# A change to a kernel

A Trainium2 kernel in Tile for eight cores. Each change is traced through the code before it is run; then its result is given, and at the end why.

## The inputs

From the reference program:

~~~python
D_MODEL = 1024
BATCH = 1
SEQ = 512
DEPTH = 1
EPS = 1e-5
GLA_HEADS = 4
GLA_DK = 128
GLA_DV = 256
GLA_RANK = 16
GLA_TAU = 16.0
GLA_CHUNK = 64
GLA_QK_DIM = GLA_HEADS * GLA_DK
GLA_V_DIM = GLA_HEADS * GLA_DV
SSD_DINNER = 2 * D_MODEL
SSD_HEADDIM = 64
SSD_HEADS = SSD_DINNER // SSD_HEADDIM
SSD_GROUPS = 4
SSD_HPG = SSD_HEADS // SSD_GROUPS
SSD_STATE = 128
SSD_CONV = 4
SSD_CONV_PAD = (1, 2)
SSD_CHUNK = 64
SSD_BC_DIM = SSD_GROUPS * SSD_STATE
SSD_CONV_DIM = SSD_DINNER + 2 * SSD_BC_DIM
N_EXPERTS = 32
TOP_K = 4
D_FF = D_MODEL
SWIGLU_LIMIT = 7.0
SWIGLU_ALPHA = 1.702
MOE_BLOCK = 128
IN_WIDTHS = (GLA_QK_DIM, GLA_QK_DIM, GLA_V_DIM, GLA_V_DIM, GLA_RANK, GLA_RANK,
             SSD_DINNER, SSD_CONV_DIM, 2 * SSD_HEADS, D_MODEL, D_MODEL)
D_IN_PROJ = sum(IN_WIDTHS)
kernel_name = 'hybrid_gla_ssd_moe_block'
_drawn_inputs = setup_float32
def setup_float32(seed: int = 0) -> dict:
    key = jax.random.key(0)
    ks = iter(jax.random.split(key, 32))
    nrm = lambda shape, scale: jax.random.normal(next(ks), shape, jnp.float32) * scale
    gain = lambda shape: 1.0 + nrm(shape, 0.02)
    L = DEPTH
    u = jax.random.uniform(next(ks), (2, L, SSD_HEADS), jnp.float32)
    dt0 = jnp.exp(u * (math.log(0.1) - math.log(0.001)) + math.log(0.001))
    dt_bias = dt0 + jnp.log(-jnp.expm1(-dt0))
    a_log = jnp.log(jax.random.uniform(next(ks), (2, L, SSD_HEADS), jnp.float32, 1.0, 16.0))
    return {
        'x': nrm((BATCH, SEQ, D_MODEL), 1.0),
        'norm_mix_g': gain((L, D_MODEL)),
        'w_in': nrm((L, D_MODEL, D_IN_PROJ), D_MODEL ** -0.5),
        'gla_fw2_f': nrm((L, GLA_RANK, GLA_QK_DIM), GLA_RANK ** -0.5),
        'gla_fb_f': nrm((L, GLA_QK_DIM), 0.1),
        'gla_fw2_b': nrm((L, GLA_RANK, GLA_QK_DIM), GLA_RANK ** -0.5),
        'gla_fb_b': nrm((L, GLA_QK_DIM), 0.1),
        'gla_norm_g': gain((L, GLA_DV)),
        'conv_w': nrm((L, SSD_CONV, SSD_CONV_DIM), SSD_CONV ** -0.5),
        'conv_b': nrm((L, SSD_CONV_DIM), 0.02),
        'dt_bias_f': dt_bias[0],
        'dt_bias_b': dt_bias[1],
        'a_log_f': a_log[0],
        'a_log_b': a_log[1],
        'ssd_d': 1.0 + nrm((L, SSD_HEADS), 0.1),
        'ssd_norm_g': gain((L, SSD_DINNER)),
        'w_up_gla': nrm((L, GLA_V_DIM, D_MODEL), GLA_V_DIM ** -0.5),
        'w_up_ssd': nrm((L, SSD_DINNER, D_MODEL), SSD_DINNER ** -0.5),
        'w_out': nrm((L, D_MODEL, D_MODEL), D_MODEL ** -0.5),
        'norm_ffn_g': gain((L, D_MODEL)),
        'w_router': nrm((L, D_MODEL, N_EXPERTS), D_MODEL ** -0.5),
        'b_router': nrm((L, N_EXPERTS), 0.01),
        'w1': nrm((L, N_EXPERTS, D_MODEL, 2 * D_FF), D_MODEL ** -0.5),
        'b1': nrm((L, N_EXPERTS, 2 * D_FF), 0.01),
        'w2': nrm((L, N_EXPERTS, D_FF, D_MODEL), D_FF ** -0.5),
        'b2': nrm((L, N_EXPERTS, D_MODEL), 0.01),
        'norm_final_g': gain((D_MODEL,)),
    }
def setup_float32(seed=0):
    import zlib
    import numpy as np
    out = dict(_drawn_inputs(seed))
    spreads = {}
    factors = {'gla_norm_g': 2.956, 'b1': 8.0, 'b2': 8.0, 'norm_final_g': 2.845}
    for name, (base, spread) in spreads.items():
        noise = np.random.default_rng([zlib.crc32(name.encode()), seed]).standard_normal(out[name].shape)
        drawn = base * np.exp(spread * noise) if base else spread * noise
        out[name] = jnp.asarray(drawn.astype(out[name].dtype))
    for name, factor in factors.items():
        out[name] = (out[name] * factor).astype(out[name].dtype)
    return out
def setup_inputs():
    return {k: jnp.asarray(v).astype(jnp.bfloat16) for k, v in setup_float32(0).items()}
~~~

## The kernel

This version passes the check below. Parts that the changes do not touch are left out, as marked.

~~~python
import numpy as np
import ml_dtypes
import concourse.bass as bass
from concourse import mybir
ACT = mybir.ActivationFunctionType
ALU = mybir.AluOpType
BF = mybir.dt.bfloat16
F32 = mybir.dt.float32
HF = mybir.dt.float16
EPS = 1e-5
EXT = 16384
CAP = 128
GROUPS = [list(range(8))]
C8 = ("core_a", "core_b", "hbm")
C4 = ("core_a", "core_b")
def input_shard_spec():
    return {
        "gla_fw2_f": (None, None, C4),
        "gla_fw2_b": (None, None, C4),
        "gla_fb_f": (None, C4),
        "gla_fb_b": (None, C4),
        "dt_bias_f": (None, C8),
        "dt_bias_b": (None, C8),
        "a_log_f": (None, C8),
        "a_log_b": (None, C8),
        "ssd_d": (None, C8),
        "w1": (None, C8, None, None),
        "b1": (None, C8, None),
        "w2": (None, C8, None, None),
    }
def _consts():
    j = np.arange(128)[:, None]
    i = np.arange(128)[None, :]
    bf = ml_dtypes.bfloat16
    sel = np.zeros((128, 8, 128), np.float32)
    for r in range(8):
        sel[32 + r, r] = 1
        sel[64 + r, r] = 1
    cb = np.concatenate(
        [
            np.eye(128),
            np.where(i >= j, 0.0, -30000.0),
            np.where(i <= j, 0.0, -30000.0),
            (i >= j).astype(np.float32),
            (i <= j).astype(np.float32),
            (j < i).astype(np.float32),
            np.ones((128, 128)),
            np.broadcast_to(np.arange(1, 129, dtype=np.float32)[None], (128, 128)),
            sel.reshape(128, 1024),
        ],
        axis=1,
    ).astype(bf)
    cf = np.zeros((128, 128 + 32 + 8), np.float32)
    cf[:, :128] = np.eye(128)
    for r in range(8):
        cf[32 + r, 128 + r * 4 : 128 + r * 4 + 4] = 1
    cf[32:36, 160] = 1
    cf[36:40, 160] = -1
    cf[36:40, 161] = 1
    cf[32:36, 162] = 1
    cf[:, 163] = -0.5
    return np.ascontiguousarray(cb), cf
def kernel(tc, ins, outs):
    nc = tc.nc
    out = outs[0]
    v, s, g, pe = nc.vector, nc.scalar, nc.gpsimd, nc.tensor
    pid = nc.partition_id()
    hd = pid // 2
    pidv = nc.vector.partition_id()
    cb_np, cf_np = _consts()
    cb_d = nc.inline_tensor(cb_np, name="cbf")
    cf_d = nc.inline_tensor(cf_np, name="cf32")
    ih_d = nc.inline_tensor(np.eye(128, dtype=np.float16), name="idh")
    import contextlib
    st = contextlib.ExitStack()
    with st:
        cp = st.enter_context(tc.sbuf_pool(name="cp", bufs=1))
        mixst = contextlib.ExitStack()
        ov = st.enter_context(tc.sbuf_pool(name="ov", bufs=1))
        ps = st.enter_context(tc.psum_pool(name="ps", bufs=8))
        def pst(shape=(128, 512), dt=F32):
            return ps.tile(list(shape), dt, tag="ps", name="ps")
        def after(later, earlier):
            tc.add_manual_dep(later.ins, earlier.ins.name, mybir.DependencyInfo(mybir.DependencyClass.NoSync, mybir.DependencyReason.DATA), reason="issue order")
        class Reg:
            def __init__(self, base, size):
                self.cur, self.end = base, base + size
            def tile(self, shape, dt, name, **kw):
                n = int(np.prod(shape[1:])) * (4 if dt == F32 else 2)
                o = self.cur
                self.cur = o + (n + 31) // 32 * 32
                assert self.cur <= self.end, (name, self.cur, self.end)
                return ov.tile(shape, dt, name=name, offset=o)
            def ring(self, shape, dt, name, bufs):
                return [self.tile(shape, dt, name + str(i)) for i in range(bufs)]
        SL = 16384
        def slot(i, n=1):
            return Reg(i * SL, n * SL)
        chunks = []
        for e in range(4):
            for nm, src in (
                ("a", ins["w1"][0, e, :, 0:1024]),
                ("b", ins["w1"][0, e, :, 1024:2048]),
                ("c", ins["w2"][0, e, :, :]),
            ):
                chunks.append((e, nm, src.rearrange("(k p) c -> p k c", p=128)))
        wt = {}
        def load_chunk(i, sl, gate=None):
            e, nm, src = chunks[i]
            t = slot(sl).tile([128, 8, 1024], BF, name="wc%d" % i)
            if gate is not None:
                g.tensor_copy(out=t[0:1, 0:8:4, 0:1], in_=gate)
            for hh in range(2):
                nc.sync.dma_start(out=t[:, hh * 4 : hh * 4 + 4, :], in_=src[:, hh * 4 : hh * 4 + 4, :])
            wt[e, nm] = t
        cb = cp.tile([128, 2048], BF, name="cb")
        cf = cp.tile([128, 168], F32, name="cf")
        identh = cp.tile([128, 128], HF, name="identh")
        nhalf = cp.tile([128, 4], F32, name="nhalf")
        g.memset(nhalf[:], -0.5)
        ncap = cp.tile([128, 1], F32, name="ncap")
        g.memset(ncap[:], -float(CAP))
        epsc = cp.tile([128, 1], F32, name="epsc")
        g.memset(epsc[:], EPS)
        rA = slot(2)
        x_sb = rA.tile([128, 4, 1024], BF, name="x_sb")
        xn = rA.tile([128, 4, 1024], HF, name="xn")
        rW = slot(3, 2)
        rX = slot(5)
        rS = slot(6)
        ap = Reg(7 * SL, 4 * SL + EXT)
        nc.scalar.dma_start(out=identh[:], in_=ih_d[:, :])
        for t in range(4):
            (nc.sync if t % 2 == 0 else nc.scalar).dma_start(out=x_sb[:, t, :], in_=ins["x"][0, t * 128 : (t + 1) * 128, :])
        win = ins["w_in"]
        w_ld = rW.tile([128, 8, 40], BF, name="w_ld")
        nc.sync.dma_start(out=w_ld[:, :, 0:32], in_=win[0, :, 3072:3104].rearrange("(kt p) c -> p kt c", p=128))
        nc.sync.dma_start(out=w_ld[:, :, 32:36], in_=win[0, :, bass.ds(8224 + pid * 4, 4)].rearrange("(kt p) c -> p kt c", p=128))
        nc.sync.dma_start(out=w_ld[:, :, 36:40], in_=win[0, :, bass.ds(8256 + pid * 4, 4)].rearrange("(kt p) c -> p kt c", p=128))
        colb = cp.tile([128, 80], BF, name="colb")
        cols = cp.tile([128, 80], F32, name="cols")
        g.memset(colb[:], 0.0)
        cpos = [0]
        def col(src, n=1, parts=slice(0, 128), at=None):
            o = cpos[0] if at is None else at
            if at is None:
                cpos[0] += n
            g.dma_start(out=colb[parts, o : o + n], in_=src)
            return cols[:, o : o + n]
        p1 = lambda a: a.rearrange("(p o) -> p o", o=1)
        gmix = col(ins["norm_mix_g"][0].rearrange("(k p) -> p k", p=128), 8)
        i_g8 = v.tensor_copy(out=cols[:, 0:8], in_=colb[:, 0:8])
        def rsq(dst, src, n, eps, parts=128):
            v.tensor_scalar(out=dst, in0=src, scalar1=n, scalar2=eps, op0=ALU.mult, op1=ALU.add)
            w = dst.shape[-1]
            g.tensor_tensor(out=dst, in0=dst, in1=nhalf[0:parts, 0:w], op=ALU.pow)
        ss = ap.tile([128, 4], F32, name="ss")
        rstd = ap.tile([128, 4], F32, name="rstd")
        xnT = rX.tile([128, 8, 512], HF, name="xnT")
        junk = rW.tile([128, 1024], BF, name="junk")
        junk2 = rW.tile([128, 1024], BF, name="junk2")
        s.preload_act_table_set("natural_log_exp_and_others")
        for t in range(4):
            if t % 2 == 0:
                s.activation(out=junk[:], in_=x_sb[:, t, :], func=ACT.Square, accum_out=ss[:, t : t + 1])
            else:
                i_sq = v.scalar_tensor_tensor(out=junk2[:], in0=x_sb[:, t, :], scalar=1.0, in1=x_sb[:, t, :], op0=ALU.mult, op1=ALU.mult, accum_out=ss[:, t : t + 1])
            s.activation(out=rstd[:, t : t + 1], in_=ss[:, t : t + 1], func=ACT.Ln, scale=1.0 / 1024, bias=epsc[:, 0:1])
            s.activation(out=rstd[:, t : t + 1], in_=rstd[:, t : t + 1], func=ACT.Exp, scale=-0.5)
            i_xn = v.tensor_scalar(out=xn[:, t, :], in0=x_sb[:, t, :], scalar1=rstd[:, t : t + 1], scalar2=None, op0=ALU.mult)
        after(i_g8, i_xn)
        for k in range(8):
            p_ = pst((128, 512), HF)
            for t in range(4):
                pe.transpose(p_[:, t * 128 : (t + 1) * 128], xn[:, t, k * 128 : (k + 1) * 128], identh[:])
            if k % 2 == 0:
                i_xt = v.tensor_scalar(out=xnT[:, k, :], in0=p_[:], scalar1=gmix[:, k : k + 1], scalar2=None, op0=ALU.mult)
            else:
                s.activation(out=xnT[:, k, :], in_=p_[:], func=ACT.Copy, scale=gmix[:, k : k + 1])
        o_ = cpos[0]
        col(p1(ins["dt_bias_f"][0]), 1, slice(32, 36), o_)
        col(p1(ins["dt_bias_b"][0]), 1, slice(36, 40), o_)
        col(p1(ins["a_log_f"][0]), 1, slice(32, 36), o_ + 1)
        col(p1(ins["a_log_b"][0]), 1, slice(36, 40), o_ + 1)
        dts = cols[:, o_ : o_ + 2]
        cpos[0] += 2
        fbf = col(p1(ins["gla_fb_f"][0]))
        fbb = col(p1(ins["gla_fb_b"][0]))
        fw2 = cp.tile([32, 2, 128], BF, name="fw2")
        v.memset(fw2[:], 0.0)
        g.dma_start(out=fw2[0:16, 0, :], in_=ins["gla_fw2_f"][0])
        g.dma_start(out=fw2[16:32, 1, :], in_=ins["gla_fw2_b"][0])
        nc.scalar.dma_start(out=cf[:], in_=cf_d[:, :])
        nc.scalar.dma_start(out=cb[:], in_=cb_d[:, :])
        ident = cb[:, 0:128]
        negf, negb = cb[:, 128:256], cb[:, 256:384]
        maskf, maskb = cb[:, 384:512], cb[:, 512:640]
        upper, ones = cb[:, 640:768], cb[:, 768:896]
        iota1 = cb[:, 896:1024]
        sel = cb[:, 1024:2048].rearrange("p (r m) -> p r m", r=8)
        identf = cf[:, 0:128]
        def load_w(name, off, n):
            t = rW.tile([128, 8, n], BF, name=name)
            nc.sync.dma_start(out=t[:], in_=win[0, :, bass.ds(off, n)].rearrange("(kt p) c -> p kt c", p=128))
            return t
# ... lines 206 to 215 left out
        after(v.tensor_copy(out=cols[:, 8:12], in_=colb[:, 8:12]), i_xt)
# ... lines 217 to 223 left out
        cbx = cp.tile([1, 256], BF, name="cbx")
# ... lines 225 to 234 left out
        wr_b = cp.tile([128, 8, 32], BF, name="wr_b")
        g.dma_start(out=wr_b[:], in_=ins["w_router"][0].rearrange("(k p) c -> p k c", p=128))
        br_bc = cp.tile([64, 32], BF, name="br_bc")
        g.dma_start(out=br_bc[:], in_=ins["b_router"][0:1, :].partition_broadcast(64))
        x_own = cp.tile([64, 1024], BF, name="x_own")
        for q in range(4):
            g.dma_start(out=x_own[q * 16 : (q + 1) * 16, :], in_=ins["x"][0, bass.ds(pid * 16 + q * 128, 16), :])
        b2_sb = cp.tile([32, 1024], BF, name="b2_sb")
# ... lines 243 to 246 left out
        def projT(w, c0=0, n=128):
            p_ = pst()
            for k in range(8):
                pe.matmul(p_[0:n, :], lhsT=w[:, k, c0 : c0 + n], rhs=xnT[:, k, :], start=(k == 0), stop=(k == 7))
            return p_
        with tc.manual_schedule(engines={mybir.EngineType.PE}):
            p_ld = projT(w_ld, 0, 40)
            lrT = ap.tile([32, 512], HF, name="lrT")
            v.tensor_copy(out=lrT[:], in_=p_ld[0:32, :])
            R8 = slice(32, 40)
            ea = ap.tile([128, 1], F32, name="ea")
            s.activation(out=ea[R8, :], in_=dts[R8, 1:2], func=ACT.Exp)
            rw = rS.tile([128, 7, 512], F32, name="rw")
            LA, A_, B_, T1, T2, T3, DT = range(7)
            PC, T4 = T1, T2
            tinyc = ap.tile([128, 1], F32, name="tinyc")
            g.memset(tinyc[:], 1e-18)
            onec = ap.tile([128, 1], F32, name="onec")
            v.memset(onec[:], 1.0)
            def R(k):
                return rw[R8, k, :]
# ... lines 268 to 278 left out
            PA = ap.tile([128, 512], BF, name="PA")
            PB = ap.tile([128, 512], BF, name="PB")
# ... lines 281 to 291 left out
            rf = ap.tile([128, 12], F32, name="rf")
# ... lines 293 to 298 left out
            bd = ap.tile([128, 8, 4], F32, name="bd")
# ... lines 300 to 303 left out
            def silu2(dst, p_):
                th = th_r[thc[0] % 2]
                thc[0] += 1
                w = p_.shape[-1]
                acts.append(s.activation(out=th[:, 0:w], in_=p_, func=ACT.Tanh, scale=0.5))
                v.scalar_tensor_tensor(out=dst, in0=th[:, 0:w], scalar=1.0, in1=p_, op0=ALU.add, op1=ALU.mult)
            q_ps = projT(w_q)
            qT = ap.tile([128, 512], HF, name="qT")
            s.activation(out=qT[:], in_=q_ps[:], func=ACT.Copy, scale=128.0 ** -0.5)
            k_ps = projT(w_k)
            kT = ap.tile([128, 512], HF, name="kT")
            v.tensor_copy(out=kT[:], in_=k_ps[:])
            gw = rX.tile([128, 4, 512], F32, name="gw")
            bc_ = ap.tile([128, 2, 2, 8], F32, name="bc_")
# ... lines 318 to 337 left out
            xp = ap.tile([128, 4, 516], HF, name="xp")
            dg = ap.tile([128, 4, 4, 128], BF, name="dg")
# ... lines 340 to 354 left out
            v_sb = ap.tile([128, 4, 128], HF, name="v_sb")
            v.tensor_copy(out=v_sb[:].rearrange("p t c -> p (t c)"), in_=v_ps[:])
            pl = cp.tile([128, 4, 512], HF, name="pl")
# ... lines 358 to 363 left out
            onesf = ap.tile([128, 128], F32, name="onesf")
            v.memset(onesf[:], 1.0)
            pe.matmul(p_r[:, 0:32], lhsT=onesf[R8, :], rhs=bd[R8].rearrange("p r i -> p (r i)"), start=True, stop=True)
            arefB = ap.tile([128, 8, 4], F32, name="arefB")
# ... lines 368 to 373 left out
            alT = ap.tile([128, 4, 8], F32, name="alT")
            beT = ap.tile([128, 4, 4, 8], F32, name="beT")
# ... lines 376 to 387 left out
            zs = ap.tile([128, 4, 256], HF, name="zs")
# ... lines 389 to 395 left out
            w_us = slot(3, 2).tile([128, 16, 1024], BF, name="w_us")
            w_ug = slot(5).tile([128, 8, 1024], BF, name="w_ug")
            w_o = slot(6).tile([128, 8, 1024], BF, name="w_o")
# ... lines 399 to 405 left out
            BC = ap.tile([128, 2, 512], HF, name="BC")
            xb_ = ap.tile([128, 512], F32, name="xb_")
# ... lines 408 to 413 left out
            xs2 = ap.tile([128, 4, 256], HF, name="xs2")
# ... lines 415 to 438 left out
            CBs = ap.tile([128, 4, 512], HF, name="CBs")
# ... lines 440 to 446 left out
            ld = ap.tile([128, 2, 512], F32, name="ld")
            rG = Reg(ap.cur, 10752)
            qd = ap.tile([128, 2, 512], BF, name="qd")
            kd = ap.tile([128, 2, 512], BF, name="kd")
            qo = ap.tile([128, 2, 3, 128], HF, name="qo")
            ko = ap.tile([128, 2, 768], HF, name="ko")
            kofs = {}
            for d in range(2):
                L = cum[d]
# ... lines 456 to 463 left out
                for n in range(3):
                    I = n + 1 if d == 0 else n
# ... lines 466 to 475 left out
            xbt = ap.tile([128, 2, 6, 256], BF, name="xbt")
            xofs = {}
            for d in range(2):
                off = 0
                for n in range(3):
                    I = n + 1 if d == 0 else n
# ... lines 482 to 491 left out
            Dx = ap.tile([128, 4, 4, 64], BF, name="Dx")
            dbf = ap.tile([128, 4], F32, name="dbf")
# ... lines 494 to 496 left out
            Wd = rC.tile([128, 4, 512], BF, name="Wd")
# ... lines 498 to 501 left out
            y1_r = rC.ring([128, 256], F32, "y1", 2)
            y2h = rC.tile([128, 4, 256], HF, name="y2h")
            for I in range(4):
                yd = pst((128, 256))
                for h in range(4):
                    pe.matmul(yd[:, h * 64 : (h + 1) * 64], lhsT=Wd[:, h, I * 128 : (I + 1) * 128], rhs=xs2[:, I, h * 64 : (h + 1) * 64], start=(h == 0), stop=False)
                yo = pst()
                ds_ = [d for d in range(2) if (I > 0 if d == 0 else I < 3)]
                for d in ds_:
                    lo, hi = (0, I) if d == 0 else (I + 1, 4)
                    for J in range(lo, hi):
                        pe.matmul(yo[:, d * 256 : (d + 1) * 256], lhsT=CBs[:, J, I * 128 : (I + 1) * 128], rhs=xbt[:, d, xofs[d, I] + J, :], start=(J == lo), stop=(J == hi - 1))
                ya, y1 = ya_r[I % 2], y1_r[I % 2]
                pe.matmul(yd[:], lhsT=ident, rhs=Dx[:, I].rearrange("p h c -> p (h c)"), start=False, stop=True)
                d0, d1 = ds_[0], ds_[-1] + 1
                v.tensor_tensor(
                    out=ya[:, d0:d1],
                    in0=yo[:, d0 * 256 : d1 * 256].rearrange("p (d h c) -> p d h c", d=d1 - d0, h=4),
                    in1=alT[:, I, d0 * 4 : d1 * 4].rearrange("p (d h) -> p d h", h=4).unsqueeze(3).to_broadcast([128, d1 - d0, 4, 64]),
                    op=ALU.mult,
                )
                fl = lambda d: ya[:, d].rearrange("p h c -> p (h c)")
                if len(ds_) == 2:
                    g.tensor_tensor(out=fl(0), in0=fl(0), in1=fl(1), op=ALU.add)
                v.tensor_tensor(out=y1[:], in0=yd[:], in1=fl(d0), op=ALU.add)
                v.tensor_tensor(out=y2h[:, I, :], in0=y1[:], in1=zs[:, I, :], op=ALU.mult)
            xoT = cp.tile([128, 512], BF, name="xoT")
            p_ = pst((128, 512), BF)
            for k in range(8):
                pe.transpose(p_[:, k * 64 : (k + 1) * 64], x_own[:, k * 128 : (k + 1) * 128], ident[0:64, 0:64])
            v.tensor_copy(out=xoT[:], in_=p_[:])
            b1r = cp.tile([64, 128], BF, name="b1r")
            g.dma_start(out=b1r[:], in_=ins["b1"][0].rearrange("e (f p) -> (e f) p", p=128))
            b1c = cp.tile([128, 4, 16], F32, name="b1c")
            p_ = pst((128, 512), BF)
            pe.transpose(p_[:, 0:64], b1r[:], ident[0:64, 0:64])
            v.tensor_copy(out=b1c[:].rearrange("p e f -> p (e f)"), in_=p_[:, 0:64])
            v.tensor_scalar(out=b1c[:, :, 8:16], in0=b1c[:, :, 8:16], scalar1=1.0, scalar2=None, op0=ALU.add)
            wr = cp.tile([128, 8, 32], F32, name="wr")
            after(v.tensor_tensor(out=wr[:], in0=wr_b[:], in1=gfn.unsqueeze(2).to_broadcast([128, 8, 32]), op=ALU.mult), i_dt)
            yT = cp.tile([128, 2, 512], HF, name="yT")
            for c in range(2):
                p_ = pst((128, 512), HF)
                for I in range(4):
                    pe.transpose(p_[:, I * 128 : (I + 1) * 128], y2h[:, I, c * 128 : (c + 1) * 128], identh[:])
                if c == 0:
                    s.copy(out=yT[:, c, :], in_=p_[:])
                else:
                    v.tensor_copy(out=yT[:, c, :], in_=p_[:])
            yx = cp.tile([128, 8, 2, 64], HF, name="yx")
            with tc.collective(replica_groups=GROUPS, shared_outs=[yx[:]], sems=1) as cc:
                inc = 0
                for c in range(2):
                    inc += cc.remote_dma_broadcast_einops(yx[:, :, c, :], yT[:, c, :], remote_sem=cc.sems[0], rearrange="R P (q S p) -> S P R (q p)", sizes=dict(q=4, p=16))
                cc.wait_inc(cc.sems[0], inc, acquire=[yx[:]])
            S_sb = ap.tile([128, 4, 512], HF, name="S_sb")
            df = [pst(), pst()]
            for d in range(2):
                for I in range(4):
                    bl = slice(I * 128, (I + 1) * 128)
                    pe.matmul(df[d][:, bl], lhsT=kd[:, d, bl], rhs=qd[:, d, bl], start=True, stop=True)
            dm = ap.tile([128, 2, 512], HF, name="dm")
            for d, m in ((0, maskf), (1, maskb)):
                v.tensor_tensor(out=r4(dm[:, d]), in0=r4(df[d][:]), in1=m.unsqueeze(1).to_broadcast([128, 4, 128]), op=ALU.mult)
            for J in range(4):
                p_ = pst()
                for I in range(4):
                    bl = slice(I * 128, (I + 1) * 128)
                    if I == J:
                        continue
                    d = 0 if I > J else 1
                    n = I - 1 if d == 0 else I
                    o = kofs[d, I] + J * 128
                    pe.matmul(p_[:, bl], lhsT=ko[:, d, o : o + 128], rhs=qo[:, d, n, :], start=True, stop=True)
                if J > 0:
                    s.copy(out=S_sb[:, J, 0 : J * 128], in_=p_[:, 0 : J * 128])
                if J < 3:
                    v.tensor_copy(out=S_sb[:, J, (J + 1) * 128 :], in_=p_[:, (J + 1) * 128 :])
                bl = slice(J * 128, (J + 1) * 128)
                v.tensor_tensor(out=S_sb[:, J, bl], in0=dm[:, 0, bl], in1=dm[:, 1, bl], op=ALU.add)
            o_ps = pst()
            for J in range(4):
                pe.matmul(o_ps[:], lhsT=v_sb[:, J, :], rhs=S_sb[:, J, :], start=(J == 0), stop=(J == 3))
            s.copy(out=pl[:, 3, :], in_=o_ps[:])
            plx = cp.tile([128, 8, 4, 64], HF, name="plx")
            with tc.collective(replica_groups=GROUPS, shared_outs=[plx[:]], sems=1) as cc:
                inc = 0
                for c in range(4):
                    inc += cc.remote_dma_broadcast_einops(plx[:, :, c, :], pl[:, c, :], remote_sem=cc.sems[0], rearrange="R P (q S p) -> S P R (q p)", sizes=dict(q=4, p=16))
                cc.wait_inc(cc.sems[0], inc, acquire=[plx[:]])
        bp = Reg(8 * SL, 3 * SL + EXT)
        bq = Reg(10 * SL, SL + EXT)
        def norm_rst(sq, n, scale, name):
            p_ = pst()
            for i in range(n):
                pe.matmul(p_[:, 0:256], lhsT=ones, rhs=sq[:, :, i, :], start=(i == 0), stop=(i == n - 1))
            r_ = rG.tile([128, 256], F32, name=name)
            i_ = s.activation(out=r_[:], in_=p_[:, 0:256], func=ACT.Ln, scale=scale, bias=epsc[:, 0:1])
            after(i_, i_pl)
            s.activation(out=r_[:], in_=r_[:], func=ACT.Exp, scale=-0.5)
            return r_
        i_pl = s.preload_act_table_set("natural_log_exp_and_others")
        for a_ in acts + [i_es, i_tn]:
            after(i_pl, a_)
        sqy = bq.tile([128, 1024], BF, name="sqy")
        s.activation(out=sqy[:], in_=yx[:].rearrange("p r c t -> p (r c t)"), func=ACT.Square)
        rsy = norm_rst(sqy[:].rearrange("p (g h t) -> p g h t", g=4, h=4), 4, 0.25 / 512, "rsy")
        yg = bq.tile([128, 16, 64], F32, name="yg")
        yg16 = bq.tile([128, 16, 64], HF, name="yg16")
        v.tensor_tensor(out=yg[:], in0=yx[:].rearrange("p r c t -> p (r c) t"), in1=sng.unsqueeze(2).to_broadcast([128, 16, 64]), op=ALU.mult)
        v.tensor_tensor(out=yg16[:].rearrange("p (g h) t -> p g h t", h=4), in0=yg[:].rearrange("p (g h) t -> p g h t", h=4), in1=rsy[:].rearrange("p (g t) -> p g t", g=4).unsqueeze(2).to_broadcast([128, 4, 4, 64]), op=ALU.mult)
        load_chunk(3, 7, gate=yx[0:1, 0, 0:2, 0:1])
        pp = pst()
        for m in range(8):
            for k in range(16):
                pe.matmul(pp[:, m * 64 : (m + 1) * 64], lhsT=w_us[:, k, m * 128 : (m + 1) * 128], rhs=yg16[:, k, :], start=(k == 0), stop=(k == 15))
        sqo = rG.tile([128, 512], BF, name="sqo")
        o_in = plx[:, :, 3, :]
        g8 = lambda a: a.rearrange("p (r t) -> p r t", r=8)
        s.activation(out=g8(sqo[:]), in_=o_in, func=ACT.Square)
        rso = norm_rst(sqo[:].rearrange("p (g h t) -> p g h t", g=4, h=2), 2, 1.0 / 256, "rso")
        og = rG.tile([128, 8, 64], F32, name="og")
        og16 = rG.tile([128, 8, 64], HF, name="og16")
        v.tensor_tensor(out=og[:], in0=o_in, in1=plx[:, :, 2, :], op=ALU.mult)
        v.tensor_tensor(out=og[:].rearrange("p (g h) t -> p g h t", h=2), in0=og[:].rearrange("p (g h) t -> p g h t", h=2), in1=gng.unsqueeze(1).unsqueeze(3).to_broadcast([128, 4, 2, 64]), op=ALU.mult)
        v.tensor_tensor(out=og16[:].rearrange("p (g h) t -> p g h t", h=2), in0=og[:].rearrange("p (g h) t -> p g h t", h=2), in1=rso[:].rearrange("p (g t) -> p g t", g=4).unsqueeze(2).to_broadcast([128, 4, 2, 64]), op=ALU.mult)
        pg = pst()
        for m in range(8):
            for k in range(8):
                pe.matmul(pg[:, m * 64 : (m + 1) * 64], lhsT=w_ug[:, k, m * 128 : (m + 1) * 128], rhs=og16[:, k, :], start=(k == 0), stop=(k == 7))
        m1 = rG.tile([128, 8, 64], F32, name="m1")
        v.scalar_tensor_tensor(out=m1[:], in0=plx[:, :, 0, :], scalar=1.0, in1=g8(pg[:]), op0=ALU.add, op1=ALU.mult)
        m2 = bq.tile([128, 8, 64], F32, name="m2")
        mx = bp.tile([128, 8, 64], HF, name="mx")
        v.scalar_tensor_tensor(out=m2[:], in0=plx[:, :, 1, :], scalar=1.0, in1=g8(pp[:]), op0=ALU.add, op1=ALU.mult)
        v.tensor_tensor(out=mx[:], in0=m1[:], in1=m2[:], op=ALU.add)
        load_chunk(4, 3, gate=yg16[0:1, 0:2, 0:1])
        load_chunk(5, 4, gate=mx[0:1, 0:2, 0:1])
        gfin_bc = bp.tile([64, 1024], BF, name="gfin_bc")
        g.dma_start(out=gfin_bc[:], in_=ins["norm_final_g"][:].rearrange("(o d) -> o d", o=1).partition_broadcast(64))
        p_h = pst()
        for m in range(8):
            for k in range(8):
                pe.matmul(p_h[:, m * 64 : (m + 1) * 64], lhsT=w_o[:, k, m * 128 : (m + 1) * 128], rhs=mx[:, k, :], start=(k == 0), stop=(k == 7))
        hT = bq.tile([128, 8, 64], F32, name="hT")
        hTf = hT[:].rearrange("p k t -> p (k t)")
        v.scalar_tensor_tensor(out=hTf, in0=p_h[:], scalar=0.5, in1=xoT[:], op0=ALU.mult, op1=ALU.add)
        sqh = bq.tile([128, 8, 64], BF, name="sqh")
        s.activation(out=sqh[:].rearrange("p k t -> p (k t)"), in_=hTf, func=ACT.Square)
        p_t = [pst(), pst()]
        for k in range(8):
            pe.transpose(p_t[k // 4][0:64, (k % 4) * 128 : (k % 4) * 128 + 128], hT[:, k, :], identf)
        p_l = pst()
        for k in range(8):
            pe.matmul(p_l[0:64, 32:33], lhsT=sqh[:, k, :], rhs=ones[:, 0:1], start=(k == 0), stop=(k == 7))
        for k in range(8):
            pe.matmul(p_l[0:64, 0:32], lhsT=hT[:, k, :], rhs=wr[:, k, :], start=(k == 0), stop=(k == 7))
        hs = bp.tile([64, 8], F32, name="hs")
        s.activation(out=hs[:, 0:1], in_=p_l[0:64, 32:33], func=ACT.Ln, scale=1.0 / 1024, bias=epsc[0:64, 0:1])
        s.activation(out=hs[:, 1:2], in_=hs[:, 0:1], func=ACT.Exp, scale=-0.5)
        pay = bp.tile([64, 1024], HF, name="pay")
        s.activation(out=pay[:, 0:512], in_=p_t[0][0:64, :], func=ACT.Copy, scale=hs[:, 1:2])
        v.tensor_scalar(out=pay[:, 512:1024], in0=p_t[1][0:64, :], scalar1=hs[:, 1:2], scalar2=None, op0=ALU.mult)
        lg = bq.tile([64, 32], F32, name="lg")
        v.scalar_tensor_tensor(out=lg[:], in0=p_l[0:64, 0:32], scalar=hs[:, 1:2], in1=br_bc[:], op0=ALU.mult, op1=ALU.add)
        m8 = bp.tile([64, 8], F32, name="m8")
        v.max(out=m8[:], in_=lg[:])
        nmx = bp.tile([64, 1], F32, name="nmx")
        v.tensor_scalar(out=nmx[:], in0=m8[:, 0:1], scalar1=-1.0, scalar2=None, op0=ALU.mult)
        el = bq.tile([64, 32], F32, name="el")
        s.activation(out=el[:], in_=lg[:], func=ACT.Exp, bias=nmx[:, 0:1])
        v.scalar_tensor_tensor(out=el[:], in0=lg[:], scalar=m8[:, 3:4], in1=el[:], op0=ALU.is_ge, op1=ALU.mult, accum_out=hs[:, 2:3])
        v.reciprocal(out=hs[:, 3:4], in_=hs[:, 2:3])
        payg = bp.tile([64, 32], HF, name="payg")
        v.tensor_scalar(out=payg[:], in0=el[:], scalar1=hs[:, 3:4], scalar2=None, op0=ALU.mult)
        rE = Reg(bp.cur, 8192)
        ev = bp.tile([128, 4, 1024], HF, name="ev")
        eg = bp.tile([128, 4, 32], HF, name="eg")
        with tc.collective(replica_groups=GROUPS, shared_outs=[ev[:], eg[:]], sems=2) as cc:
            inc = cc.remote_dma_broadcast_einops(ev[:], pay[:], remote_sem=cc.sems[0], repeat="R (q p) f -> S (R p) q f", sizes=dict(q=4))
            inc2 = cc.remote_dma_broadcast_einops(eg[:], payg[:], remote_sem=cc.sems[1], repeat="R (q p) f -> S (R p) q f", sizes=dict(q=4))
            cc.wait_inc(cc.sems[1], inc2, acquire=[eg[:]])
            cc.wait_inc(cc.sems[0], inc, acquire=[ev[:]])
        h = bp.tile([64, 1024], F32, name="h")
        s.copy(out=h[:, 0:512], in_=p_t[0][0:64, :])
        v.tensor_copy(out=h[:, 512:1024], in_=p_t[1][0:64, :])
        p_ = pst((128, 512), HF)
        pe.transpose(p_[0:32, 0:64], payg[:], identh[0:64, 0:64])
        gT = bp.tile([32, 64], HF, name="gT")
        s.copy(out=gT[:], in_=p_[0:32, 0:64])
        Gl = bp.tile([128, 4, 4], HF, name="Gl")
        v.tensor_copy(out=Gl[:], in_=eg[:, :, bass.ds(pidv * 4, 4)])
        M = bp.tile([128, 4, 4], HF, name="M")
        v.tensor_scalar(out=M[:], in0=Gl[:], scalar1=0.0, scalar2=None, op0=ALU.is_gt)
        load_chunk(6, 5, gate=M[0:1, 0:2, 0:1])
        load_chunk(7, 6, gate=M[0:1, 0:2, 0:1])
        p_p = pst()
        Mf = M[:].rearrange("p q e -> p (q e)")
        pe.matmul(p_p[:, 0:16], lhsT=upper, rhs=Mf, start=True, stop=False)
        for q in range(3):
            pe.matmul(p_p[:, (q + 1) * 4 : 16], lhsT=ones, rhs=M[:, q : q + 1, :].to_broadcast([128, 3 - q, 4]), start=False, stop=(q == 2))
        pm = bp.tile([128, 16], F32, name="pm")
        v.scalar_tensor_tensor(out=pm[:], in0=p_p[:, 0:16], scalar=1.0, in1=Mf, op0=ALU.add, op1=ALU.mult)
        P = bp.tile([128, 4, 4, 128], HF, name="P")
        xg = bp.tile([128, 8, 512], HF, name="xg")
        gs = bp.tile([128, 4], F32, name="gs")
        PT = bp.tile([128, 4, 512], HF, name="PT")
        act_r = bp.ring([128, 8, 128], HF, "act", 2)
        gt_r = bp.ring([128, 512], F32, "gt", 2)
        ln_r = bp.ring([128, 512], HF, "ln", 2)
        tht_r = bp.ring([128, 512], HF, "tht", 2)
        Yg = bp.tile([128, 4, 1024], HF, name="Yg")
        def dispatch():
            for q in range(4):
                for e in range(4):
                    v.tensor_scalar(out=P[:, q, e, :], in0=iota1, scalar1=pm[:, q * 4 + e : q * 4 + e + 1], scalar2=None, op0=ALU.is_equal)
            p_x = [pst() for _ in range(8)]
            for q in range(4):
                for k in range(8):
                    pe.matmul(p_x[k][:], lhsT=ev[:, q, k * 128 : (k + 1) * 128], rhs=P[:, q].rearrange("p e s -> p (e s)"), start=(q == 0), stop=(q == 3))
            for k in range(8):
                if k % 2 == 0:
                    v.tensor_scalar(out=xg[:, k, :], in0=p_x[k][:], scalar1=gfn[:, k : k + 1], scalar2=None, op0=ALU.mult)
                else:
                    s.activation(out=xg[:, k, :], in_=p_x[k][:], func=ACT.Copy, scale=gfn[:, k : k + 1])
            p_g = pst()
            for e in range(4):
                for q in range(4):
                    pe.matmul(p_g[:, e : e + 1], lhsT=P[:, q, e, :], rhs=Gl[:, q, e : e + 1], start=(q == 0), stop=(q == 3))
            v.tensor_scalar(out=gs[:], in0=p_g[:, 0:4], scalar1=0.5, scalar2=None, op0=ALU.mult)
            for e in range(4):
                p_ = pst((128, 512), HF)
                for q in range(4):
                    pe.transpose(p_[:, q * 128 : (q + 1) * 128], P[:, q, e, :], identh[:])
                s.copy(out=PT[:, e, :], in_=p_[:])
        def expert(e, wa, wb, wc):
            act = act_r[e % 2]
            for m in range(2):
                pgt, pln = pst(), pst()
                for w, p_ in ((wa, pgt), (wb, pln)):
                    for f in range(4):
                        c = (m * 4 + f) * 128
                        for k in range(8):
                            pe.matmul(p_[:, f * 128 : (f + 1) * 128], lhsT=w[:, k, c : c + 128], rhs=xg[:, k, e * 128 : (e + 1) * 128], start=(k == 0), stop=(k == 7))
                gt, ln, th = gt_r[m], ln_r[m], tht_r[m]
                for f in range(4):
                    fb = slice(f * 128, (f + 1) * 128)
                    v.tensor_scalar(out=gt[:, fb], in0=pgt[:, fb], scalar1=b1c[:, e, m * 4 + f : m * 4 + f + 1], scalar2=7.0, op0=ALU.add, op1=ALU.min)
                s.activation(out=th[:], in_=gt[:], func=ACT.Tanh, scale=0.851)
                for f in range(4):
                    fb = slice(f * 128, (f + 1) * 128)
                    v.tensor_scalar(out=ln[:, fb], in0=pln[:, fb], scalar1=b1c[:, e, 8 + m * 4 + f : 9 + m * 4 + f], scalar2=8.0, op0=ALU.add, op1=ALU.min)
                v.scalar_tensor_tensor(out=gt[:], in0=th[:], scalar=1.0, in1=gt[:], op0=ALU.add, op1=ALU.mult)
                v.scalar_tensor_tensor(out=act[:, m * 4 : m * 4 + 4, :].rearrange("p f s -> p (f s)"), in0=ln[:], scalar=-6.0, in1=gt[:], op0=ALU.max, op1=ALU.mult)
            for n in range(2):
                p_ = pst()
                for f in range(8):
                    pe.matmul(p_[:], lhsT=act[:, f, :], rhs=wc[:, f, n * 512 : (n + 1) * 512], start=(f == 0), stop=(f == 7))
                s.activation(out=Yg[:, e, n * 512 : (n + 1) * 512], in_=p_[:], func=ACT.Copy, scale=gs[:, e : e + 1])
        def combine(n, q):
            p_ = pst()
            for e in range(4):
                pe.matmul(p_[:], lhsT=PT[:, e, q * 128 : (q + 1) * 128], rhs=Yg[:, e, n * 512 : (n + 1) * 512], start=(e == 0), stop=(e == 3))
            return p_
        Ma = bq.tile([128, 4, 32], HF, name="Ma")
        g.tensor_scalar(out=Ma[:], in0=eg[:], scalar1=0.0, scalar2=None, op0=ALU.is_gt)
        p_c = pst()
        for q in range(4):
            pe.matmul(p_c[:, 0:32], lhsT=ones, rhs=Ma[:, q, :], start=(q == 0), stop=(q == 3))
        cnt = bp.tile([128, 33], F32, name="cnt")
        cnti = bp.tile([128, 2], mybir.dt.int32, name="cnti")
        s.activation(out=cnt[:, 0:32], in_=p_c[:, 0:32], func=ACT.Relu, bias=ncap[:, 0:1], accum_out=cnt[:, 32:33])
        s.copy(out=cnti[:, 0:1], in_=cnt[:, 32:33])
        dispatch()
        for e in range(4):
            expert(e, wt[e, "a"], wt[e, "b"], wt[e, "c"])
            if e == 0:
                load_chunk(8, 0)
                load_chunk(9, 1)
                load_chunk(10, 2)
            if e == 1:
                load_chunk(11, 7)
        p_b = [pst(), pst()]
        h2 = h
        for n in range(2):
            nb = slice(n * 512, (n + 1) * 512)
            pe.matmul(p_b[n][0:64, :], lhsT=gT[:], rhs=b2_sb[:, nb], start=True, stop=True)
            v.tensor_tensor(out=h2[:, nb], in0=p_b[n][0:64, :], in1=h[:, nb], op=ALU.add)
        tail = Reg(3 * SL, 3 * SL)
        part = [tail.tile([128, 4, 512], HF, "part%d" % n) for n in range(2)]
        rv = [tail.tile([64, 512], HF, "rv%d" % n) for n in range(2)]
        fin = [tail.tile([64, 512], F32, "fin%d" % n) for n in range(2)]
        fg = [tail.tile([64, 512], F32, "fg%d" % n) for n in range(2)]
        fo = [tail.tile([64, 512], BF, "fo%d" % n) for n in range(2)]
        jk = [tail.tile([64, 512], BF, "jkk%d" % n) for n in range(2)]
        fall = [tail.tile([128, 4, 512], BF, "fall%d" % n) for n in range(2)]
        for n in range(2):
            for q in range(4):
                p_ = combine(n, q)
                if q % 2 == 0:
                    v.tensor_copy(out=part[n][:, q, :], in_=p_[:])
                else:
                    s.copy(out=part[n][:, q, :], in_=p_[:])
        def reduce_scatter(dst, src, n):
            with tc.collective(replica_groups=GROUPS, shared_ins=[src[:]], shared_outs=[dst[:]], sems=1, stream=n) as cc:
                inc = cc.remote_dma_broadcast_einops(dst[:], src[:], remote_sem=cc.sems[0], reduce="R (S p) q f -> S (q p) f", op=ALU.add, sizes=dict(q=4))
                cc.wait_inc(cc.sems[0], inc, acquire=[dst[:]])
        for n in range(2):
            reduce_scatter(rv[n], part[n], n)
        nover = nc.values_load(cnti[0:1, 0:1], min_val=0, max_val=2048)
        ow = [slot(i).tile([128, 8, 1024], BF, name="ow%d" % i) for i in range(3)]
        rvo = [tail.tile([64, 512], HF, "rvo%d" % n) for n in range(2)]
        parto = [tail.tile([128, 4, 512], HF, "parto%d" % n) for n in range(2)]
        with tc.If(nover > 0):
            for n in range(2):
                g.memset(parto[n][:], 0.0)
            with tc.For_i(0, 512 // CAP - 1):
                v.tensor_scalar(out=pm[:], in0=pm[:], scalar1=float(CAP), scalar2=None, op0=ALU.subtract)
                dispatch()
                for e in range(4):
                    for i in range(3):
                        nc.sync.dma_start(out=ow[i][:], in_=chunks[3 * e + i][2])
                    expert(e, ow[0], ow[1], ow[2])
                for n in range(2):
                    for q in range(4):
                        p_ = combine(n, q)
                        v.tensor_tensor(out=parto[n][:, q, :], in0=parto[n][:, q, :], in1=p_[:], op=ALU.add)
            for n in range(2):
                nb = slice(n * 512, (n + 1) * 512)
                reduce_scatter(rvo[n], parto[n], n)
                v.tensor_tensor(out=h2[:, nb], in0=rvo[n][:], in1=h2[:, nb], op=ALU.add)
        for n in range(2):
            nb = slice(n * 512, (n + 1) * 512)
            v.tensor_tensor(out=fin[n][:], in0=rv[n][:], in1=h2[:, nb], op=ALU.add)
            s.activation(out=jk[n][:], in_=fin[n][:], func=ACT.Square, accum_out=hs[:, 4 + n : 5 + n])
            if n == 1:
                v.tensor_tensor(out=hs[:, 6:7], in0=hs[:, 4:5], in1=hs[:, 5:6], op=ALU.add)
                rsq(hs[:, 6:7], hs[:, 6:7], 1.0 / 1024, EPS, 64)
            v.tensor_tensor(out=fg[n][:], in0=fin[n][:], in1=gfin_bc[:, nb], op=ALU.mult)
        v.tensor_scalar(out=fo[0][:], in0=fg[0][:], scalar1=hs[:, 6:7], scalar2=None, op0=ALU.mult)
        s.activation(out=fo[1][:], in_=fg[1][:], func=ACT.Copy, scale=hs[:, 6:7])
        with tc.collective(replica_groups=GROUPS, shared_outs=[fall[0][:], fall[1][:]], sems=2) as cc:
            incs = [cc.remote_dma_broadcast_einops(fall[n][:], fo[n][:], remote_sem=cc.sems[n], repeat="R (q p) f -> S (R p) q f", sizes=dict(q=4)) for n in range(2)]
            for n in range(2):
                cc.wait_inc(cc.sems[n], incs[n], acquire=[fall[n][:]])
        for n in range(2):
            for q2 in range(2):
                (nc.sync if q2 == 0 else nc.scalar).dma_start(
                    out=out[0, q2 * 256 : (q2 + 1) * 256, n * 512 : (n + 1) * 512].rearrange("(q p) f -> p q f", p=128),
                    in_=fall[n][:, q2 * 2 : q2 * 2 + 2, :],
                )
~~~

## The check

Each version is built for the chip and then run in the instruction-level simulator with its race detector on. The run must end, and the outputs must be finite and agree with the reference within bounds. A version can fail by a data race, a semaphore race, a deadlock, NaN or inf, wrong values, a read of memory that it has not written, or a refusal by the build. The simulator fills memory that was never written with NaN and refuses most reads of bytes that still belong to an earlier tile. Tile gives a tile its slot at its first write; tiles of one tag take their slots in the order in which the code first writes them, while other ready work may be reordered; a deadlock over slots is found when the kernel is built.

## Change 1, to the kernel above

~~~diff
--- before.py
+++ after.py
@@ -9,7 +9,7 @@
 HF = mybir.dt.float16
 EPS = 1e-5
 EXT = 16384
-CAP = 128
+CAP = 64
 GROUPS = [list(range(8))]
 C8 = ("core_a", "core_b", "hbm")
 C4 = ("core_a", "core_b")
@@ -711,10 +711,13 @@
         ln_r = bp.ring([128, 512], HF, "ln", 2)
         tht_r = bp.ring([128, 512], HF, "tht", 2)
         Yg = bp.tile([128, 4, 1024], HF, name="Yg")
+        iotac = slot(7).tile([128,128],BF,name="iotac")
+        v.memset(iotac[:], -5000.0)
+        v.tensor_copy(out=iotac[:,0:CAP], in_=iota1[:,0:CAP])
         def dispatch():
             for q in range(4):
                 for e in range(4):
-                    v.tensor_scalar(out=P[:, q, e, :], in0=iota1, scalar1=pm[:, q * 4 + e : q * 4 + e + 1], scalar2=None, op0=ALU.is_equal)
+                    v.tensor_scalar(out=P[:, q, e, :], in0=iotac[:], scalar1=pm[:, q * 4 + e : q * 4 + e + 1], scalar2=None, op0=ALU.is_equal)
             p_x = [pst() for _ in range(8)]
             for q in range(4):
                 for k in range(8):
~~~

### Trace

1. Hunks in order.
   - `CAP` goes from 128 to 64. This reaches `ncap` (memset to `-float(CAP)`), the trip count `512 // CAP - 1`, and the subtraction from `pm`.
   - A new tile `iotac`, [128,128] BF, 256 bytes per partition, sits at `slot(7)`, offset 7*16384 = 114688, in pool `ov`. `v.memset` writes all of it, then `v.tensor_copy` writes columns 0..63.
   - `dispatch()` reads `iotac[:]` where it read `iota1`. It is called once before the experts and once per trip inside `tc.If`.

2. The `CAP` arithmetic. Trips: 512//64 - 1 = 7, plus the first pass, gives 8 windows of 64, which covers 512 tokens. `pm` holds rank 1..512 for a chosen token and 0 otherwise. First pass: ranks 1..64 match columns 0..63. First trip: `pm` minus 64, so ranks 65..128 match. Seventh trip: minus 448, so ranks 449..512 match. No rank is counted twice, provided columns 64..127 match nothing.

3. Can columns 64..127 match? They hold -5000 rounded to bf16, near -4992. The lowest `pm` is 0 - 448 = -448. No match occurs, so those columns of `P` are zero. `nover` is the sum of Relu(count - 64) over 32 experts. With 512*4/32 = 64 tokens per expert on average, any imbalance makes it positive, so the `If` branch will normally be taken; its bound 2048 still holds. The values close.

4. Operand legality. `v.memset` and `v.tensor_copy` run on VectorE with SBUF bf16 operands, all starting at partition 0. `iota1` comes from `cb`, loaded early. `iotac[:]` has the same shape and dtype as `iota1`. Every byte of `iotac` is written before its first read, under its own name. This closes.

5. Who else owns the bytes at 114688? `bp = Reg(8 * SL, ...)` starts at 131072 and `bq` at 163840, so neither touches slot 7. `ap` began at 7*SL, but those tiles are earlier ones. `load_chunk(3, 7, gate=yx[0:1, 0, 0:2, 0:1])` makes `wc3` by `slot(sl).tile([128, 8, 1024], BF, ...)`: 8*1024*2 = 16384 bytes, all of slot 7. Chunk 3 is e = 1, "a", so `wt[1, "a"]` is `wc3`.

6. Is `wc3` finished when `iotac` is first written? Its first write (the `g.tensor_copy` gate) and its two DMAs come in code order before `v.memset(iotac[:], -5000.0)`. Its readers come later: `expert(e, wt[e, "a"], ...)` at e = 1, in `lhsT=w[:, k, c : c + 128]` with `w` = `wa`. So `wc3` is live across the whole first `dispatch()`.

7. Following the waits. Tile frees a tile after all its accessors. `iotac` gets its slot at the memset, which therefore needs the release of `wc3`. That release needs expert 1's matmuls. Those read `rhs=xg[:, k, e * 128 : (e + 1) * 128]`, and `xg` is evacuated from `p_x`, whose matmuls read `P`. `P` is written by `v.tensor_scalar(out=P[:, q, e, :], in0=iotac[:], ...)`, which needs the memset. The chain is memset, `wc3` release, expert 1, `xg`, `P`, memset: a cycle with no way out on any schedule.

8. Could reordering break it? Giving `iotac` the bytes before `wc3` is not available, because `wc3` is written first in code and no reader of it can run without `xg`. The cycle stands whatever the queue order, since it runs through the release of `wc3` and through data alone.

9. The second owner of the slot. After expert 1, `load_chunk(11, 7)` makes `wc11`, e = 3 "c", again all of slot 7. `iotac` has a later reader: `dispatch()` inside `tc.If(nover > 0)`. So `wc11` would wait for a release that follows the branch, while expert 3 before the branch reads `wc11` and feeds `Yg`, `combine` and the reduce. This is a second cycle of the same kind.

10. Other places. Slots 0 to 2 for `ow` and slots 3 to 5 for `tail` hold weights whose expert reads precede them in code, so they are untouched. PSUM tags and collective semaphores keep their order.

11. Weighing. The arithmetic of the smaller capacity is sound. The placement is not: `iotac` claims bytes of the live `wc3`. If the overlap were not held back by a wait, the memset would instead destroy 256 bytes per partition of expert 1's weights and the read would be refused as another tile's data, but slot allocation at first write makes the wait come first. The forecast is a slot deadlock found at build.

Verdict before the run: it deadlocks (chance of passing: 3 in 100).

### Result

The version deadlocked.

~~~text
concourse.bass_interp.DeadlockException: Deadlock detected!
Tile wc8_1654 (needed by I-1655, InstDMACopy from kernel.py::114) is waiting for a slot of tag 'offset=0 bytes=16384 bufs=1 align_bytes=32' of pool 'ov' (bufs=1); all of that tag's slots are held by wc0_250.
Tile wc9_1657 (needed by I-1658, InstDMACopy from kernel.py::114) is waiting for a slot of tag 'offset=16384 bytes=16384 bufs=1 align_bytes=32' of pool 'ov' (bufs=1); all of that tag's slots are held by wc1_254.
Tile wc10_1660 (needed by I-1661, InstDMACopy from kernel.py::114) is waiting for a slot of tag 'offset=32768 bytes=16384 bufs=1 align_bytes=32' of pool 'ov' (bufs=1); all of that tag's slots are held by wc2_257.
Tile iotac_1360 (needed by I-1361, InstMemset from kernel.py::715) is waiting for a slot of tag 'offset=114688 bytes=256 bufs=1 align_bytes=32' of pool 'ov' (bufs=1); live tiles on the bytes of that tag's free slots: wc3_972.
Tile fall0_2206 (needed by I-3186, InstRemoteDMABroadcastHostgenTriggerAnt from kernel.py::846) is waiting for a slot of tag 'offset=71680 bytes=4096 bufs=1 align_bytes=32' of pool 'ov' (bufs=1); live tiles on the bytes of that tag's free slots: wc5_1193.
Tile fall1_2207 (needed by I-3186, InstRemoteDMABroadcastHostgenTriggerAnt from kernel.py::846) is waiting for a slot of tag 'offset=75776 bytes=4096 bufs=1 align_bytes=32' of pool 'ov' (bufs=1); live tiles on the bytes of that tag's free slots: wc5_1193.
If the tiles on a line above must be live at the same time, raise bufs= for their tag or give some of them another tag.
If tiles on the same bytes must be live at the same time, give one of them other bytes, for example with offset= or a larger ring window.
Core 0, ins I-1362, InstTensorCopy from kernel.py::716 deadlocked waiting for instruction I-1361, InstMemset from kernel.py::715 to complete in instruction I-1362
[cut]
~~~

## Trying a fix

Steps 5 to 9 found it: `iotac_1360`, 256 bytes at 114688, waits on `wc3_972`. The `wc8` to `wc10`, `fall0` and `fall1` lines are waits behind it. The repair needs bytes free through both `dispatch()` calls; `bp` ends at 55168 of 65536, so it has them.

~~~diff
--- before.py
+++ after.py
@@ -712,5 +712,5 @@
         tht_r = bp.ring([128, 512], HF, "tht", 2)
         Yg = bp.tile([128, 4, 1024], HF, name="Yg")
-        iotac = slot(7).tile([128,128],BF,name="iotac")
+        iotac = bp.tile([128, 128], BF, name="iotac")
         v.memset(iotac[:], -5000.0)
         v.tensor_copy(out=iotac[:,0:CAP], in_=iota1[:,0:CAP])
~~~

In `bp`, `iotac` takes 186048 to 186304, above the last `bq` tile, which ends at 177664. Any older `ap` or `rG` tile there has its last reader earlier in the code, and no later tile claims the bytes. `cnt` and `cnti` move up by 256, ending at 55424 of 65536. The remaining risk is the `If` branch, which the smaller `CAP` makes likely to run for seven trips with its collectives; its arithmetic and `tail` space hold. Chance of passing: 85 in 100.

The patched version passed the check.

The run confirms that `iotac` in `bp` builds and passes; nothing was run on a chip. It does not show how many trips the `If` branch took. The patch cures the fault, keeps the whole change and gives up only 256 bytes of `bp`. The forecast on older `ap` and `rG` tiles guesses at left-out lines.

## Why change 1 failed

The rule that decides the case is settled for Tile: of tiles placed by offset that overlap, the first writes keep program order, and each waits for the last use of the tiles written earlier on its bytes. Before the change `dispatch()` read `iota1`, which lies in `cb` with bytes of its own in pool `cp`, and nothing was placed in slot 7 between `wc3` and `wc11`.

On a chip. The build stops while the instructions are being ordered, so no program exists and nothing reaches a chip.

The trace in hindsight. The forecast was right, and step 7 decided it. Step 8's first reason holds as well: the two tiles overlap by offset, so `wc3`, written first in code, keeps its place before `iotac`, though their sizes differ. Step 9's second cycle, `wc11` against `iotac`, does not appear in the printed part of the message; by the code it is real, and the patched version lacks it, because `iotac` no longer lies in slot 7.

To carry over. When a change places a new tile at a fixed offset, list every tile that overlaps its bytes, in the order of their first writes in the code, the tiles written after it included. For each pair, check that no use of the earlier tile depends on the first write of the later one, be it directly or indirectly, for example through other data, a slot wait or a `tc.If` that is scheduled as one unit.
